# A change to a kernel

A Trainium2 kernel in Tile. Each change is traced through the code before it is run; then its result is given, and at the end why.

## The inputs

From the reference program:

~~~python
D_MODEL = 1024
BATCH = 1
SEQ = 1024
DEPTH = 2
PLE_DIM = 256
D_FF = 4 * D_MODEL
N_EVEN = (DEPTH + 1) // 2
N_ODD = DEPTH // 2
EPS = 1e-6
DIFF_DH = 64
DIFF_HEADS = D_MODEL // 256
DIFF_WIDTH = DIFF_HEADS * 2 * DIFF_DH
SWA_DH = 64
SWA_WIDTH = D_MODEL - DIFF_WIDTH
SWA_HEADS = SWA_WIDTH // SWA_DH
DILATED_CONFIGS = ((128, 1), (512, 4), (2048, 16))
Q_BLOCK = 128
SSM_GROUP_CH = 16
SSM_STATE = 64
SSM_WIDTH = D_MODEL // 2
SSM_GROUPS = SSM_WIDTH // SSM_GROUP_CH
CONV_WIDTH = D_MODEL - SSM_WIDTH
CONV_K = 3
EVEN_IN = 3 * DIFF_WIDTH + 3 * SWA_WIDTH
ODD_IN = SSM_WIDTH + 3 * CONV_WIDTH
kernel_name = 'hybrid_diffattn_dilated_s5_shortconv_trunk'
~~~

The reference program's inputs, by name, type and shape:

~~~text
x: float32 [1, 1024, 1024]
p: float32 [2, 1, 1024, 256]
norm_mix: float32 [2, 1024]
norm_mlp: float32 [2, 1024]
norm_ple: float32 [2, 1024]
w_mlp_in: float32 [2, 1024, 4096]
w_mlp_out: float32 [2, 4096, 1024]
w_ple_proj: float32 [2, 256, 1024]
w_ple_gate: float32 [2, 1024, 1024]
attn_w_in: float32 [1, 1024, 3072]
attn_w_out: float32 [1, 1024, 1024]
diff_lq1: float32 [1, 64]
diff_lk1: float32 [1, 64]
diff_lq2: float32 [1, 64]
diff_lk2: float32 [1, 64]
diff_sub_gain: float32 [1, 128]
rc_w_in: float32 [1, 1024, 2048]
rc_w_out: float32 [1, 1024, 1024]
ssm_lambda_re: float32 [1, 32, 64]
ssm_lambda_im: float32 [1, 32, 64]
ssm_log_dt: float32 [1, 32]
ssm_b_re: float32 [1, 32, 64, 16]
ssm_b_im: float32 [1, 32, 64, 16]
ssm_c_re: float32 [1, 32, 16, 64]
ssm_c_im: float32 [1, 32, 16, 64]
ssm_d: float32 [1, 32, 16]
ssm_w_glu: float32 [1, 512, 512]
conv_w: float32 [1, 3, 512]
norm_final: float32 [1024]
~~~

## The kernel

This version passes the check below. Parts that the changes do not touch are left out, as marked.

~~~python
# ... lines 1 to 6 stand in the diff
from contextlib import ExitStack
F32 = mybir.dt.float32
F32R = mybir.dt.float32r
BF16 = mybir.dt.bfloat16
I32 = mybir.dt.int32
AF = mybir.ActivationFunctionType
# ... lines 13 to 15 left out
LEFT, RIGHT = "left", "right"
P = 128
T = 1024
H = 512
D = 1024
KB = D // P
FB = 32
EPS = 1e-6
NEG = -1e30
class Weave:
    def __init__(self, fill, ratio):
        self.fill, self.ratio = fill, ratio
        self.lanes = {}
        self.now = self.main = self.filled = 0.0
    def add(self, lane, wait, f):
        self.lanes.setdefault(lane, []).append((self.now + wait, f))
    def fill_one(self):
        c = next(self.fill, None)
        if c is None:
            return False
        self.now += c
        self.filled += c
        return True
    def drain(self, until):
        while not until():
            heads = sorted((l[0][0], n) for n, l in self.lanes.items() if l)
            due = heads and heads[0][0] <= self.now
            if (not due or self.filled < self.main) and self.fill_one():
                continue
            lane = heads[0][1]
            _, f = self.lanes[lane].pop(0)
            t0 = self.now
            c = f()
            self.now = t0 + c
            self.main += c * self.ratio
    def finish(self):
        while self.fill_one():
            pass
class Trunk:
    def __init__(self, tc, A):
# ... lines 56 to 62 stand in the diff
        self.nc.vector.tensor_tensor(out, full, hi.bitcast(F32), ALU.subtract)
    def wtile(self, src, keep=None):
        raw = self.wp.tile([P, 1024], F32, tag="wr", bufs=2, name="wr")
        self.nc.sync.dma_start(raw, src)
        pool, n = (keep, KB - 3) if keep else (self.wp, 3)
        h = pool.tile([P, 1024], F32R, tag="wh", bufs=n, name="wh")
        l = pool.tile([P, 1024], F32R, tag="wl", bufs=n, name="wl")
        self.hi(h, raw)
        self.post(("a", 1024))
        self.weng.tensor_tensor(l, raw, h.bitcast(F32), ALU.subtract)
        return h, l
    def mm3(self, ps, L, R, first, last):
        mm = self.nc.tensor.matmul
        mm(ps, L[0], R[0], start=first, stop=False)
        mm(ps, L[0], R[1], start=False, stop=False)
        mm(ps, L[1], R[0], start=False, stop=last)
    def bank(self, w=H):
        pool = self.mp
        if self.mx is not None:
            pool = self.mp if self.bn % 8 < 2 else self.mx
            self.bn += 1
        t = pool.tile([P, 512], F32, tag="mm", name="mm")
        return t[:, :w]
    def stat_add(self, acc, h, first, pool):
        nc = self.nc
        if first:
            nc.scalar.activation(acc, h, AF.Square)
        else:
# ... lines 91 to 97 stand in the diff
        self.hi(ah, acc)
        self.lo(al, acc, ah)
        def sums(ps):
            nc.tensor.matmul(ps, self.ones, ah, start=True, stop=False)
            nc.tensor.matmul(ps, self.ones, al, start=False, stop=True)
        return self.rstd_of(sums, pool, width, tags2, bank or self.bank)
    def rstd_sum(self, accs, pool, width, tags, bank=None):
        def sums(ps):
            for a in accs:
                self.nc.tensor.matmul(ps, self.ones.bitcast(F32), a, start=a is accs[0], stop=a is accs[-1])
        return self.rstd_of(sums, pool, width, tags, bank or self.bank)
    def rstd_of(self, sums, pool, width, tags2, bank):
        nc = self.nc
        def fin(out, n_mean, eps, eng=nc.vector):
            ps = bank(width)
            sums(ps)
            v = pool.tile([P, width], F32, tag=tags2[0], bufs=tags2[2], name="rs_v")
            t = pool.tile([P, width], F32, tag=tags2[1], bufs=tags2[2], name="rs_t")
            nc.vector.tensor_scalar(v, ps, 1.0 / n_mean, eps, ALU.mult, ALU.add)
            nc.scalar.activation(t, v, AF.Ln)
            nc.scalar.activation(out, t, AF.Exp, scale=-0.5)
            eng.tensor_tensor(t, out, out, ALU.mult)
            if eng is nc.vector:
                eng.scalar_tensor_tensor(t, t, -0.5, v, ALU.mult, ALU.mult)
                eng.scalar_tensor_tensor(out, t, 1.5, out, ALU.add, ALU.mult)
            else:
                eng.tensor_tensor(t, t, v, ALU.mult)
                eng.tensor_scalar(t, t, -0.5, 1.5, ALU.mult, ALU.add)
# ... lines 126 to 132 stand in the diff
        self.hi(a, h, scale=g)
        self.nc.vector.scalar_tensor_tensor(b, h, g, a.bitcast(F32), ALU.mult, ALU.subtract)
        return a, b
    def gain(self, i, k):
        return self.gains[:, i * KB + k : i * KB + k + 1]
    def run(self):
        tc, nc, A = self.tc, self.nc, self.A
        pool = tc.tile_pool
        with pool(name="w", bufs=1, side=LEFT) as self.wp, \
# ... lines 142 to 150 left out
            xp = nxt.enter_context(pool(name="xs0", bufs=1, side=LEFT))
            for l in range(2):
                if l == 0:
                    self.attention(xp)
                with pool(name=f"md{l}", bufs=6, space=PSUM, reuse_waits="tile") as self.mx, ExitStack() as rs:
                    self.bn = 0
                    if l == 1:
                        self.recurrent(xp)
                    xq = rs.enter_context(pool(name=f"xq{l}", bufs=1, side=RIGHT, reuse_waits="tile"))
                    hs = ExitStack()
                    hp = hs.enter_context(pool(name=f"h{l}", bufs=1, side=RIGHT, reuse_waits="tile"))
                    self.ss = ExitStack()
                    sp = self.ss.enter_context(pool(name=f"st{l}", bufs=1, side=RIGHT, reuse_waits="tile"))
                    h, xs, st = self.out_proj(l, xp, hp, xq, sp)
                    nxt.close()
                    with pool(name=f"hid{l}", bufs=1, side=LEFT, reuse_waits="tile") as dp:
                        xs, st = self.mlp(l, h, xs, st, dp, hp, xq)
                    hs.close()
                    nxt = ExitStack()
                    xp = nxt.enter_context(pool(name=f"xs{l + 1}", bufs=1, side=LEFT, reuse_waits="tile"))
                    tp = rs.enter_context(pool(name=f"pl{l}", bufs=1, side=RIGHT, reuse_waits="tile"))
                    if l == 0:
                        self.ple(l, xs, st, tp, xp)
                    else:
                        self.ple_last(xs, st, tp, xp)
# ... lines 176 to 179 left out
    def consts(self):
        nc, A, cp = self.nc, self.A, self.cp
# ... lines 182 to 185 left out
        self.ones = cp.tile([P, P], F32R, name="ones")
        self.hi(self.ones, o)
        self.gains = cp.tile([P, 7 * KB], F32, name="gains")
        nc.sync.dma_start(self.gains, A["gains"])
    def dram(self):
        dp = self.dp
        self.y_d = [[dp.tile([P, T], F32, name=f"y{k}{s}") for s in "hl"] for k in range(KB)]
        self.pp_d = [[dp.tile([P, T], F32, name=f"pp{l}{m}") for m in range(KB)] for l in range(2)]
        self.s5_d = [[dp.tile([P, 512], F32, name=f"s5_{q}_{j}") for j in range(8)] for q in range(8)]
# ... lines 195 to 197 left out
    def chains(self, jobs, kbs):
        ps = [self.bank() for _ in jobs]
        for k in kbs:
            for (w, xs, col, n), b in zip(jobs, ps):
                s = slice(n * H, n * H + H)
                wk = col(k)
                self.mm3(b, (wk[0], wk[1]), (xs[k][0][:, s], xs[k][1][:, s]), k == kbs[0], k == kbs[-1])
# ... lines 205 to 208 left out
    def blocks(self, src, xs, count, kbs, out, lead=2, split=None, pre=()):
        m = 0
        while m < count:
            g = lead if m == 0 else 1
            ws = [pre[m + j] if m + j < len(pre) else self.wtile(src[m + j]) for j in range(g)]
            if m == 0 and split:
                jobs = [(w, self.cols(w), n, self.bank()) for w in ws for n in range(2)]
                for part in (kbs[:split], kbs[split:]):
                    for w, col, n, b in jobs:
                        s = slice(n * H, n * H + H)
                        for k in part:
                            self.mm3(b, col(k), (xs[k][0][:, s], xs[k][1][:, s]), k == kbs[0], k == kbs[-1])
                for j, (_, _, n, b) in enumerate(jobs):
                    out(j // 2, n, b)
                m += g
                continue
            jobs = [(w, xs, self.cols(w), n) for w in ws for n in range(2)]
# ... lines 226 to 228 left out
            else:
                for j, b in enumerate(self.chains(jobs, kbs)):
                    out(m + j // 2, j % 2, b)
            m += g
    def stats_new(self, acc, sq):
        return {"acc": None, "at": acc, "sq": sq}
    def stat_block(self, st, h):
        nc = self.nc
        if st["acc"] is None:
            st["acc"] = st["at"][0].tile([P, T], F32, tag=st["at"][1], bufs=st["at"][2], name="acc")
            nc.scalar.activation(st["acc"], h, AF.Square)
        else:
            sq = st["sq"][0].tile([P, T], F32, tag=st["sq"][1], bufs=st["sq"][2], name="sq")
            nc.scalar.activation(sq, h, AF.Square)
            nc.vector.tensor_tensor(st["acc"], st["acc"], sq, ALU.add)
    def rstd_full(self, st, rp, pool, n_z=4):
        r = rp.tile([P, T], F32, tag="rstd", bufs=1, name="rstd")
        hs = [slice(0, H), slice(H, T)]
# ... lines 247 to 255 left out
    def out_proj(self, l, xp, hp, xq, sp):
        nc, A = self.nc, self.A
# ... lines 258 to 268 left out
        h, xs, st = {}, [], self.stats_new((sp, "acc", 1), (sp, "sq", 1) if l == 0 else (xp, "rstd", 1))
# ... lines 270 to 281 left out
        nc, A = self.nc, self.A
# ... lines 283 to 328 left out
        nc, A = self.nc, self.A
        hn, nxs, st, ld, rs = {}, [], self.stats_new((xp, "rstd", 1), (tp, "sq", 1)), {}, []
# ... lines 331 to 352 left out
        self.st1, self.xs = st, nxs
    def ple_last(self, xs, st0, tp, wp):
        nc, A = self.nc, self.A
        ws, r, last, sq = {}, [], [], []
# ... lines 357 to 371 left out
        for t0, n in ((0, 512), (512, 256), (768, 256)):
            s = slice(t0, t0 + n)
            hn, acc = [], tp.tile([P, H], F32, tag="acc", bufs=2, name="acc")[:, :n]
            done, gate = {}, {}
# ... lines 376 to 386 left out
            def add(m):
# ... lines 388 to 392 left out
                else:
                    sq.append(tp.tile([P, H], F32, tag="sq", bufs=3, name="sq")[:, :n])
# ... lines 395 to 399 left out
            pps = []
            for m in range(KB):
                pps.append(tp.tile([P, H], F32, tag="pp", bufs=3, name="pp")[:, :n])
# ... lines 403 to 479 left out
        nc, A, tc = self.nc, self.A, self.tc
# ... lines 481 to 487 left out
                return pr.tile([P, G], dt, name="tiny", tag="tiny", bufs=13)
# ... lines 489 to 571 left out
    def s5_quad(self, q, pr, pw, rv, cr, ci, rot, sgn, nsgn):
        nc, A = self.nc, self.A
# ... lines 574 to 609 left out
        ct, st = big("ct"), big("st")
# ... lines 611 to 613 left out
        for j in range(7):
# ... lines 615 to 617 left out
            lo, hi = slice(0, n), slice(n, 2 * n)
# ... lines 619 to 627 left out
        def later():
# ... lines 629 to 632 left out
            kp = self.bank()
# ... lines 634 to 650 left out
        tc, nc, A = self.tc, self.nc, self.A
# ... lines 652 to 684 left out
    def rc_run(self):
        nc, A, ap = self.nc, self.A, self.ap
        v = nc.vector
        zt = lambda n="z": ap.tile([P, H], F32, name=n, tag="z", bufs=10)
        state = {}
        def load(q):
            state[q] = [ap.tile([P, 512], F32R if j < 6 else F32, name=f"s{j}", tag=f"s{j}", bufs=2) for j in range(8)]
# ... lines 692 to 694 left out
        self.rT = self.cp.tile([P, 8], F32, name="rT1")
        def rt():
            ps = self.bank(8)
            for t in range(8):
                nc.tensor.matmul(ps[:, t : t + 1], self.st1["acc"][:, t * P : t * P + P], self.ones[:, 0:1].bitcast(F32), start=True, stop=True)
# ... lines 700 to 707 left out
        def uproj(sb, outer=False):
# ... lines 709 to 711 left out
            def mm(ps, t, k):
# ... lines 713 to 738 left out
        def conv(cb):
# ... lines 740 to 765 left out
            for n in range(2):
                o = n * H
                acc = zt("cacc")
# ... lines 769 to 777 left out
        def fillers():
            yield from uproj(1)
            state["u1"] = True
            for cb in range(4):
                yield from conv(cb)
        load(0)
        for _ in uproj(0, True):
            pass
# ... lines 786 to 789 left out
        def quad(q):
            box = {}
            def f_t():
# ... lines 793 to 795 left out
                ps = self.bank()
# ... lines 797 to 800 left out
                self.hi(box["u"][0], ps)
                self.lo(box["u"][1], ps, box["u"][0])
                wv.add("s", 3.6, f_s)
                return 0.43
            def f_s():
                Mh, Ml, Gh, Gl, Ch, Cl, ct, st = state[q]
                uh, ul = box["u"]
                ps = self.bank()
                for g in range(4):
                    c = slice(g * P, g * P + P)
                    self.mm3(ps[:, c], (Gh[:, c], Gl[:, c]), (uh[:, c], ul[:, c]), True, True)
                S, t2 = zt("S"), zt("t2")
                tp, bt = slice(0, 64), slice(64, 128)
                v.tensor_tensor(S, ps, ct, ALU.mult)
                v.tensor_tensor(t2[tp], ps[bt], st[bt], ALU.mult)
                v.tensor_tensor(t2[bt], ps[tp], st[tp], ALU.mult)
                v.tensor_tensor(S, S, t2, ALU.add)
                X = zt("X")
                for g in range(4):
                    c = slice(g * P, g * P + P)
                    v.tensor_tensor_scan(X[:, c], self.dec[:, 4 * q + g : 4 * q + g + 1].to_broadcast([P, P]), S[:, c], 0.0, ALU.mult, ALU.add)
                t3, Y = zt("t3"), zt("Y")
                k3 = lambda a, r=slice(0, P): a[r].rearrange("p (g k) -> p g k", g=4)[:, :, 0:127]
                y3 = Y.rearrange("p (g k) -> p g k", g=4)
                v.memset(y3[:, :, 0:1], 0.0)
                v.tensor_tensor(k3(t3, tp), k3(X, bt), k3(st, bt), ALU.mult)
                v.tensor_tensor(k3(t3, bt), k3(X, tp), k3(st, tp), ALU.mult)
                v.tensor_tensor(k3(X), k3(X), k3(ct), ALU.mult)
                v.tensor_tensor(y3[:, :, 1:128], k3(X), k3(t3), ALU.subtract)
                box["x"] = [ap.tile([P, H], F32R, name="xc", tag=t, bufs=2) for t in ("xch", "xcl")]
                self.hi(box["x"][0], Y)
                self.lo(box["x"][1], Y, box["x"][0])
                wv.add("y", 14.5, f_y)
                return 1.27
            def f_y():
                Mh, Ml, Gh, Gl, Ch, Cl, ct, st = state.pop(q)
                uh, ul = box["u"]
                xh, xl = box["x"]
                ps = self.bank()
                for g in range(4):
                    c = slice(g * P, g * P + P)
                    self.mm3(ps[:, c], (uh[:, c], ul[:, c]), (Mh[:, c], Ml[:, c]), True, False)
                    self.mm3(ps[:, c], (xh[:, c], xl[:, c]), (Ch[:, c], Cl[:, c]), False, True)
                if q % 2 == 0:
                    state["Y"] = ap.tile([P, T], F32, name="Ya", tag="Ya", bufs=1)
                Ya = state["Y"]
                o = Ya.rearrange("p (t h g c) -> p h g t c", t=8, h=2, c=16)[:, q % 2]
                nc.scalar.copy(o, ps.rearrange("p (g t c) -> p g t c", g=4, c=16))
# ... lines 849 to 851 left out
            def f_g():
                Ya, b = state["Y"], q // 2
                for n in range(2):
                    ps = self.bank()
# ... lines 856 to 859 left out
                    nc.scalar.activation(a, ps, AF.Square)
                    v.tensor_scalar(a, a, 0.044715, 1.0, ALU.mult, ALU.add)
                    v.tensor_tensor(c, a, ps, ALU.mult)
                    nc.scalar.activation(c, c, AF.Sigmoid, scale=2.0 * math.sqrt(2.0 / math.pi))
                    v.tensor_tensor(c, c, ps, ALU.mult)
                    gh, gl = [ap.tile([P, H], F32R, name="gg", tag="z", bufs=10) for _ in range(2)]
                    self.hi(gh, c)
                    self.lo(gl, c, gh)
                    s = slice(n * H, n * H + H)
# ... lines 869 to 872 left out
        for q in range(8):
            if q == 4:
                while "u1" not in state:
# ... lines 876 to 878 left out
        wv.drain(lambda: not any(wv.lanes.values()))
        wv.finish()
    def attention(self, xp):
        tc, nc, A = self.tc, self.nc, self.A
# ... lines 883 to 928 stand in the diff
        yield 0.0
        for m in range(KB):
            if m == 2:
                w2 = self.wtile(A["w_pp"][2 * l + 1])
            ww = w if m < 4 else w2
            for n in range(2):
                s = slice(n * H, (n + 1) * H)
                b = self.bank()
                for k in range(2):
                    c = slice(k * 512 + (m % 4) * P, k * 512 + (m % 4) * P + P)
# ... lines 939 to 957 stand in the diff
        e = cp.tile([P, 2], F32, name="lexp")
        nc.scalar.activation(e, s, AF.Exp)
        self.nlam = cp.tile([P, 1], F32, name="nlam")
        lam_init = 0.8 - 0.6 * math.exp(-0.3 * 0)
        nc.vector.tensor_tensor(self.nlam, e[:, 1:2], e[:, 0:1], ALU.subtract)
# ... lines 963 to 966 left out
    def qk_out(self, i, which, n, ps):
        nc, ap = self.nc, self.ap
        d = self.qkt.setdefault(i, {})
        if which not in d:
            d[which] = [ap.tile([P, T], F32R, name=f"{which}{c}", tag=f"{which}{c}", bufs=2) for c in range(2)]
# ... lines 972 to 984 stand in the diff
            dst = d[which][c]
            nc.sync.dma_start(dst[me, t].bitcast(F32), h[me].bitcast(F32))
            nc.sync.dma_start(dst[ot, t].bitcast(F32), (h if which == "q" else l)[me].bitcast(F32))
    def qk(self, i):
        w1 = self.wtile(self.A["w_in0"][2 * i + 1])
        yield 0.0
        for which in "kq":
            w = w1
            for n in range(2):
                if n and which == "k":
                    w1 = self.wtile(self.A["w_in0"][2 * i])
                ps = self.bank()
                for k in range(KB):
                    c, s = slice(k * P, k * P + P), slice(n * H, n * H + H)
                    self.mm3(ps, (w[0][:, c], w[1][:, c]), (self.xs[k][0][:, s], self.xs[k][1][:, s]), k == 0, k == KB - 1)
                    if k < KB - 1:
# ... lines 1001 to 1021 stand in the diff
                c = slice((k % 4) * 256, (k % 4) * 256 + 256)
                s = slice(tb * P, tb * P + P)
# ... lines 1024 to 1053 stand in the diff
                next(gens[n])
        def step():
            while state["n"] < len(fill):
                n = state["n"]
                prime(n)
                if not may(fill[n]):
                    return None
                c = next(gens[n], None)
                if c is not None:
                    prime(n + 1)
                    return c
                done.add(fill[n])
                state["n"] += 1
            return None
        steps = [(i, qp) for i in range(8) for qp in range(4)]
        ratio = [1.3, 1.3, 1.3, 1.2, 1.1, 1.1, 1.1, 1.1]
# ... lines 1070 to 1076 stand in the diff
                at = max(at + 0.13, free[e]) + (0.1 + n / 1200 if e == "a" else 0.07 + n / 960)
                free[e] = at
            return at
        def urgent(at, *chain):
            for e, n in chain:
                c = 0.1 + n / 1200 if e == "a" else 0.07 + n / 960
                at = max(at + 0.13, min(free[e], at + 0.13 + HW)) + c
                free[e] = max(free[e] + c, at)
# ... lines 1085 to 1091 stand in the diff
            t["now"] += c
            t["fill"] += c
            return True
        def run_one(lane):
            due, i, f = lanes[lane].pop(0)
            t["now"] = max(t["now"], due())
            c = f()
            t["now"] += c
            t["main"] += c * ratio[i]
        def s_task(u):
            i, c, qb, st = u
            w = (qb + 1) * P
            def when():
                if t["maps"] == self.n_maps or ("qk", i) not in done:
                    return None
                return banks["S"][0 if w <= 512 else 1]
            def f():
                cost = self.emit_s(u, live)
                t["maps"] += 1
                at = t["now"]
                for n in range(0, w, 512):
                    k = min(512, w - n)
                    at += 2 * k / 2400
                    e = post(at, ("d", k))
                    take("S", e)
                e = post(e, ("a", w))
                if i < 4 and c:
                    self.combine(u, live)
                    t["maps"] -= 1
                    e = post(e, ("d", 1), ("d", 1), ("d", w))
                if c or i >= 4:
                    sdone[st, c, qb] = e + 0.13
                if qb == 7 and c:
                    state["s"] = i + 1
                return cost
            return when, i, f
        def t_tasks(st, c):
            i, qp = st
            box = {}
# ... lines 1131 to 1137 stand in the diff
                    if kp == 0:
                        box["maps"] = [live.pop((i, c or 0, qb)) for qb in (2 * qp, 2 * qp + 1)]
                    u = self.trans(box["maps"], qp, kp)
                    wd = 384 if kp == qp else 512
                    at = urgent(t["now"] + 0.43, ("a", wd), ("d", wd)) + 0.13
                    take("tp", at)
                    t["th"] += 1
                    lanes["pv"].append(((lambda: max(at, banks["o"][0] if kp == 0 else 0.0)), i, mk_pv(kp, u)))
                    if kp == qp:
# ... lines 1147 to 1149 left out
            def mk_pv(kp, u):
                def f():
                    if kp == 0:
                        box["o"] = self.o_half()
                    self.pvu(i, c or 0, qp, kp, u, box["o"])
                    t["th"] -= 1
                    cost = 0.64 if i < 4 else 0.43
                    if kp == qp:
# ... lines 1158 to 1169 stand in the diff
                        if qp == 3 and c != 0:
                            state["pv"] = i
                    return cost
                return f
            return [mk_t(kp) for kp in range(qp + 1)]
        def add_u(e, i, f):
            def u():
                nxt = f()
                at = t["now"] + 0.25
                if nxt:
                    at = post(at, *[("d", 2)] * 3, ("a", 2), ("a", 2), *[("d", 2)] * 4)
                    add_u(at, i, nxt)
                else:
                    at = post(at, ("d", 256))
                    post(at, ("a", 256), ("d", 256))
                take("S", at)
                return 0.25
            lanes["u"].append(((lambda: max(e + 0.13, banks["S"][0])), i, u))
        for st in steps:
            lanes["s"] += [s_task(u) for u in self.s_units(st)]
# ... lines 1190 to 1195 stand in the diff
            if (lane is None or t["fill"] < t["main"] - 2.0) and fill_step():
                continue
# ... lines 1198 to 1212 stand in the diff
        return [(i, c, qb, st) for qb in qbs for c in range(2)] if i < 4 else [(i, c, qb, st) for c in range(2) for qb in qbs]
    def emit_s(self, u, live):
        nc, ap = self.nc, self.ap
        i, c, qb, st = u
        if live.setdefault("tab", -1) < i // 4:
            live["tab"] = i // 4
            self.tab = ap.tile([P, T], F32, name="tab", tag="tab", bufs=1)
            nc.sync.dma_start(self.tab, self.A["tab"][i // 4])
        qk = self.qkt[i]
        w = (qb + 1) * P
        q = slice(qb * P, qb * P + P)
        me = slice(64 * c, 64 * c + 64)
        pt = ap.tile([P, T], F32, name="p", tag="p", bufs=self.n_maps)
        m = 3e38
        for n in range((w + 511) // 512):
            k = slice(n * 512, min(w, n * 512 + 512))
            S = self.sp.tile([P, 512], F32, name="S", tag="S")[:, : k.stop - k.start]
            nc.tensor.matmul(S, qk["q"][c][:, q], qk["k"][c][:, k], start=True, stop=False)
            nc.tensor.matmul(S, qk["ql"][me, q], qk["k"][c][me, k], start=False, stop=True)
            m2 = ap.tile([P, 1], F32, name="m", tag="m", bufs=6)
            nc.vector.tensor_tensor_reduce(pt[:, k], S, self.tab[:, T - w + k.start : T - w + k.stop], -0.125, m, ALU.add, ALU.min, m2)
            m = m2
        if c == 0 and qb % 2 == 0:
            live[st, "den"] = ap.tile([P, 4], F32, name="den", tag="den", bufs=6)
        den = live[st, "den"][:, 2 * (qb % 2) + c : 2 * (qb % 2) + c + 1]
        nc.scalar.activation(pt[:, :w], pt[:, :w], AF.Exp, bias=m, scale=-1.0, accum_out=den)
        live[i, c, qb] = pt
        return max(0.21, w * 0.00084)
    def combine(self, u, live):
        nc = self.nc
        i, c, qb, st = u
        w = (qb + 1) * P
        d0, d1 = [live[st, "den"][:, 2 * (qb % 2) + j : 2 * (qb % 2) + j + 1] for j in range(2)]
        p0, p1 = live[i, 0, qb], live.pop((i, 1, qb))
# ... lines 1247 to 1250 left out
    def trans(self, maps, qp, kp):
        nc, ap = self.nc, self.ap
        tps = self.tp.tile([P, 512], F32, name="tp", tag="tp", bufs=2)
        spans = []
        for kb in (2 * kp, 2 * kp + 1):
            off = (kb % 2) * 256
            js = (0, 1) if 2 * qp >= kb else (1,)
            for n, j in enumerate(js):
# ... lines 1259 to 1266 stand in the diff
        return th, tl, spans
    def pvu(self, i, c, qp, kp, unit, o):
        nc = self.nc
        th, tl, spans = unit
        for kb, off, n in spans:
            q = slice(off, off + n)
            oq = o[:, 256 - n : 256]
            first, fin = kb == 0, kb == 2 * qp + 1
            v = self.vt[i // 2, kb]
            if i < 4:
                h0 = (i % 2) * 256
                self.mm3(oq, (v[:, h0 : h0 + 128], v[:, h0 + 128 : h0 + 256]), (th[:, q], tl[:, q]), first, fin)
            else:
                h0 = ((i % 2) * 2 + c) * 128
                vv = v[:, h0 : h0 + 128]
                nc.tensor.matmul(oq, vv, th[:, q], start=first, stop=False)
                nc.tensor.matmul(oq, vv, tl[:, q], start=False, stop=fin)
    def out_a(self, st, o, live):
        nc, ap = self.nc, self.ap
# ... lines 1286 to 1295 stand in the diff
                nc.tensor.matmul(ps[:, j : j + 1], sq[:, j * P : j * P + P], self.ones[:, 0:1].bitcast(F32), start=True, stop=True)
            rd, x, y, f = tiny("rd"), tiny("vx"), tiny("vy"), tiny("vf")
            v.reciprocal(rd, den)
            v.tensor_tensor(x, ps[:, 0:2], rd, ALU.mult)
            v.tensor_tensor(x, x, rd, ALU.mult)
            v.tensor_scalar(x, x, 1.0 / P, 1e-5, ALU.mult, ALU.add)
            nc.scalar.activation(y, x, AF.Ln)
            nc.scalar.activation(f, y, AF.Exp, scale=-0.5)
            v.tensor_tensor(y, f, f, ALU.mult)
            v.scalar_tensor_tensor(y, y, -0.5, x, ALU.mult, ALU.mult)
            v.scalar_tensor_tensor(f, y, 1.5, f, ALU.add, ALU.mult)
# ... lines 1307 to 1313 stand in the diff
        return sums
    def out_b(self, st, c, o, live):
# ... lines 1316 to 1332 stand in the diff
            v.tensor_tensor(y, y, ps, ALU.mult)
            self.y_out(st, y)
        return scale
    def spread(self, fs):
        ps = self.sp.tile([P, 512], F32, name="S", tag="S")[:, :256]
        for j, f in enumerate(fs):
            self.nc.tensor.matmul(ps[:, j * P : j * P + P], f, self.ident, start=True, stop=True)
        return ps
    def y_out(self, st, y):
# ... lines 1342 to 1345 left out
        self.hi(yh, y)
        self.lo(yl, y, yh)
        s = slice(qp * 256, qp * 256 + 256)
# ... lines 1349 to 1353 left out
def host(I):
# ... lines 1355 to 1357 left out
    A = {}
    A["xT"] = c(f("x")[0].T).reshape(KB, P, T)
# ... lines 1360 to 1363 left out
    qk = []
    for i in range(8):
        q0 = (0 if i < 4 else 1536) + (i % 4) * P
        qk += [w[:, q0 : q0 + P], w[:, q0 + 512 : q0 + 512 + P]]
    A["w_in0"] = c(np.stack([mtiles(b)[0] for b in qk]))
    v = []
    for vc in range(4):
        v0 = (1024 if vc < 2 else 2560) + (vc % 2) * 256
        v.append(w[:, v0 : v0 + 256].reshape(2, 4, P, 256).transpose(0, 2, 1, 3).reshape(2, P, 1024))
# ... lines 1373 to 1376 left out
    tb = np.where((d >= 0) & (cnt > 0), 8.0 * np.log(np.maximum(cnt, 1)), NEG)
    A["tab"] = np.stack([ta, tb]).astype(np.float32)
# ... lines 1379 to 1384 left out
    gb, gc, xt = [mtiles(w[:, 512 + j * 512 : 1024 + j * 512]) for j in range(3)]
    A["w_c"] = c(np.stack([x[j] for j in range(4) for x in (gc, xt, gb)]))
# ... lines 1387 to 1395 left out
    A["sgn"] = np.concatenate([-np.ones((64, 1)), np.ones((64, 1))]).astype(np.float32)
# ... lines 1397 to 1400 left out
    A["lqk"] = c(np.broadcast_to(l, (P, 256)))
    A["sub_gain"] = c(f("diff_sub_gain")[0].reshape(P, 1))
    return A
def kernel(**inputs):
# ... lines 1405 to 1409 left out
    A = {n: nc.dram_tensor(n, a.shape, mybir.dt.from_np(a.dtype), kind="ExternalInput").ap() for n, a in arrays.items()}
# ... lines 1411 to 1414 left out
    y = got.reshape(D, 8, P).transpose(2, 1, 0).reshape(1, T, D)
    return np.ascontiguousarray(y)
~~~

## The check

Each version is built for the chip and then run in the instruction-level simulator with its race detector on. The run must end, and the outputs must be finite and agree with the reference within bounds. A version can fail by a data race, a semaphore race, a deadlock, NaN or inf, wrong values, a read of memory that it has not written, or a refusal by the build. The simulator fills memory that was never written with NaN and refuses most reads of bytes that still belong to an earlier tile. Tile gives a tile its slot at its first write; tiles of one tag take their slots in the order in which the code first writes them, while other ready work may be reordered; a deadlock over slots is found when the kernel is built. The race detector takes semaphore waits and drains, with what follows from them, as order. Queue order serves between TensorE's matmuls and transposes, except in the row-tile case below; on another engine it does not order a compute instruction's write after an earlier compute instruction's read, whatever the distance. It also counts as data races, when nothing orders them, two engines on one PSUM bank and 32-partition quadrant, reads included; two matmuls from different row tiles of one tiling mode into one bank and quadrant; and two Pool instructions in which different Q7 cores both read or both write the same 16 partitions, the cores being counted from each operand's start partition. A wait on an engine's compute instruction covers its earlier compute instructions. Most reads of SBUF or PSUM bytes last written under another tensor's name are refused, padding included.

## Change 1, to the kernel above

~~~diff
--- before.py
+++ after.py
@@ -1,6 +1,6 @@
 import math
-PRIO=('pv','u','t','s');HW=0.6;NM=7
-EPSW=0.0
+PRIO=('t','pv','s','u');HW=0.6;NM=6;TH=2;PP0=1;YB=1
+EPSW=-0.3
 import concourse.bass as bass
 import concourse.tile as tile
 from concourse import mybir
@@ -56,7 +56,8 @@
         self.tc, self.nc, self.A = tc, tc.nc, A
         self.mx = None
         self.n_maps = NM
-        self.post = lambda *chain: None
+        self.post = self.chained = lambda *chain: None
+        self.new = False
     def hi(self, out, in_, scale=1.0):
         self.nc.scalar.activation(out, in_, AF.Copy, scale=scale)
     def lo(self, out, full, hi):
@@ -91,7 +92,7 @@
             sq = pool.tile([P, acc.shape[1]], F32, tag="p", bufs=self.n_maps, name="sq")
             nc.scalar.activation(sq, h, AF.Square)
             nc.vector.tensor_tensor(acc, acc, sq, ALU.add)
-    def rstd_split(self, acc, pool, width, tags, tags2=("z", "z", 3), bank=None):
+    def rstd_split(self, acc, pool, width, tags, tags2=("z", "z", 4), bank=None):
         nc = self.nc
         ah = pool.tile([P, width], F32R, tag=tags[0], bufs=tags[2], name="rs_a")
         al = pool.tile([P, width], F32R, tag=tags[1], bufs=tags[2], name="rs_b")
@@ -126,7 +127,7 @@
                 eng.tensor_tensor(out, t, out, ALU.mult)
         return fin
     def rstd(self, out, acc, pool, width, n_mean, eps):
-        self.rstd_split(acc, pool, width, ("th", "tl", 2))(out, n_mean, eps)
+        self.rstd_split(acc, pool, width, ("th", "tl", TH))(out, n_mean, eps)
     def xsplit(self, h, g, xp):
         a = xp.tile([P, T], F32R, tag="xh", bufs=KB, name="xh")
         b = xp.tile([P, T], F32R, tag="xl", bufs=KB, name="xl")
@@ -883,46 +884,77 @@
         with tc.tile_pool(name="at", bufs=1, side=RIGHT) as self.ap, \
              tc.tile_pool(name="sps", bufs=3, space=PSUM) as self.sp, \
              tc.tile_pool(name="tps", bufs=1, space=PSUM) as self.tp:
-            self.at_start(xp)
+            self.o2, self.on = None, 0
+            v0 = self.at_start(xp)
             self.weng = nc.gpsimd
-            self.at_run()
+            self.at_run(v0)
             self.weng = nc.vector
     def at_start(self, xp):
         nc, A, ap = self.nc, self.A, self.ap
-        pps = self.ple_proj(0, ["p"] * 4)
-        for _ in range(12):
-            next(pps)
-        hs = [slice(0, H), slice(H, T)]
-        xt = [ap.tile([P, T], F32, name="x", tag=("q0", "q1", "k0", "k1")[k % 4], bufs=2) for k in range(KB)]
-        acc = [ap.tile([P, H], F32, name="acc", tag="p", bufs=self.n_maps) for s in hs]
-        for n, s in enumerate(hs):
-            for k in range(KB):
-                nc.sync.dma_start(xt[k][:, s], A["xT"][k][:, s])
-                self.stat_add(acc[n], xt[k][:, s], k == 0, ap)
-        self.w0 = {x: self.wtile(self.A["w_in0"][x == "k"]) for x in "qk"}
-        r = ap.tile([P, T], F32, name="rstd", tag="p", bufs=self.n_maps)
+        v = nc.vector
+        w = {}
         self.xs = [[xp.tile([P, T], F32R, tag=t, bufs=KB, name=t) for t in ("xh", "xl")] for k in range(KB)]
-        for n, s in enumerate(hs):
-            for _ in range(10):
-                next(pps, None)
-            self.rstd(r[:, s], acc[n], ap, H, D, EPS)
-            for k in range(KB):
-                x = xt[k][:, s]
-                nc.vector.scalar_tensor_tensor(x, x, self.gain(0, k), r[:, s], ALU.mult, ALU.mult)
-                self.hi(self.xs[k][0][:, s], x)
-                self.lo(self.xs[k][1][:, s], x, self.xs[k][0][:, s])
-        for _ in pps:
-            pass
+        ps = {(x, n): (self.sp.tile([P, 512], F32, name="S", tag="S") if x == "k" else self.tp.tile([P, 512], F32, name="tp", tag="tp", bufs=2))
+              for x in "kq" for n in range(2)}
+        acc = [ap.tile([P, T], F32, name="acc", tag="p", bufs=self.n_maps) for _ in range(2)]
+        sq = [None, None]
+        for k in range(KB):
+            x = ap.tile([P, T], F32, name="x", tag=("q0", "q1", "k0", "k1")[k % 4], bufs=2)
+            if k == 0:
+                w["k"] = self.wtile(A["w_in0"][1])
+            nc.sync.dma_start(x, A["xT"][k])
+            if k == 0:
+                w["q"] = self.wtile(A["w_in0"][0])
+            self.hi(self.xs[k][0], x, scale=self.gain(0, k))
+            v.scalar_tensor_tensor(self.xs[k][1], x, self.gain(0, k), self.xs[k][0].bitcast(F32), ALU.mult, ALU.subtract)
+            if k < 2:
+                nc.scalar.activation(acc[k], x, AF.Square)
+            else:
+                sq = ap.tile([P, T], F32, name="sq", tag="p", bufs=self.n_maps)
+                nc.scalar.activation(sq, x, AF.Square)
+                (nc.gpsimd if k % 2 else v).tensor_tensor(acc[k % 2], acc[k % 2], sq, ALU.add)
+            c = slice(k * P, k * P + P)
+            for y in "kq":
+                for n in range(2):
+                    s = slice(n * H, n * H + H)
+                    self.mm3(ps[y, n], (w[y][0][:, c], w[y][1][:, c]), (self.xs[k][0][:, s], self.xs[k][1][:, s]), k == 0, k == KB - 1)
         self.lam()
-    def ple_proj(self, l, tags):
+        self.r0 = ap.tile([P, T], F32, name="rstd", tag="rstd", bufs=1)
+        self.rT0 = ap.tile([P, 8], F32, name="rT", tag="rT", bufs=1)
+        self.qkt, self.vt = {}, {}
+        v0 = self.vproj(0)
+        next(v0)
+        for _ in range(8):
+            next(v0)
+        self.rstd_tokens(self.rT0, acc, ap, lambda w: self.sp.tile([P, 512], F32, name="S", tag="S")[:, :w])
+        for n in range(2):
+            s = slice(n * H, n * H + H)
+            self.rstd_sum([a[:, s] for a in acc], ap, H, ("z", "z", 4), lambda w: self.o_half(H))(self.r0[:, s], D, EPS)
+            for y in "kq":
+                self.qk_out(0, y, n, ps[y, n])
+        return v0
+    def rstd_tokens(self, out, accs, pool, bank):
+        nc = self.nc
+        v = nc.vector
+        ps = bank(8)
+        for t in range(8):
+            for a in accs:
+                nc.tensor.matmul(ps[:, t : t + 1], a[:, t * P : t * P + P], self.ones[:, 0:1].bitcast(F32), start=a is accs[0], stop=a is accs[-1])
+        x, y = [pool.tile([P, 8], F32, name="rt", tag="rt", bufs=2) for j in range(2)]
+        v.tensor_scalar(x, ps, 1.0 / D, EPS, ALU.mult, ALU.add)
+        nc.scalar.activation(y, x, AF.Ln)
+        nc.scalar.activation(out, y, AF.Exp, scale=-0.5)
+        v.tensor_tensor(y, out, out, ALU.mult)
+        v.scalar_tensor_tensor(y, y, -0.5, x, ALU.mult, ALU.mult)
+        v.scalar_tensor_tensor(out, y, 1.5, out, ALU.add, ALU.mult)
+    def ple_proj(self, l):
         nc, A, ap = self.nc, self.A, self.ap
         ps = []
         w = self.wtile(A["w_pp"][2 * l])
         for k in range(2):
             raw = self.wp.tile([P, T], F32, tag="wr", bufs=2, name="praw")
             nc.sync.dma_start(raw, A["pT"][l, k])
-            h = ap.tile([P, T], F32R, tag=tags[2 * k], bufs=self.n_maps if tags[0] == "p" else 2, name="ph")
-            lo = ap.tile([P, T], F32R, tag=tags[2 * k + 1], bufs=self.n_maps if tags[0] == "p" else 2, name="pl")
+            h, lo = [ap.tile([P, T], F32R, tag=t + str(k), bufs=2, name="ph") for t in "qk"]
             self.hi(h, raw)
             self.lo(lo, raw, h)
             ps.append((h, lo))
@@ -939,19 +971,20 @@
                     self.mm3(b, (ww[0][:, c], ww[1][:, c]), (ps[k][0][:, s], ps[k][1][:, s]), k == 0, k == 1)
                     if k == 0:
                         yield 0.65
-                t = ap.tile([P, H], F32, name="ppo", tag="z", bufs=3)
+                t = ap.tile([P, H], F32, name="ppo", tag="z", bufs=4)
                 if n:
                     nc.vector.tensor_copy(t, b)
                 else:
                     nc.scalar.copy(t, b)
+                self.chained(("d" if n else "a", H))
                 nc.sync.dma_start(self.pp_d[l][m][:, s], t)
                 yield 0.65
     def lam(self):
         nc, A, cp = self.nc, self.A, self.cp
-        l = self.ap.tile([P, 4 * 64], F32, name="lqk", tag="z", bufs=3)
+        l = self.ap.tile([P, 4 * 64], F32, name="lqk", tag="z", bufs=4)
         nc.sync.dma_start(l, A["lqk"])
         s = cp.tile([P, 2], F32, name="lsum")
-        j = self.ap.tile([P, 64], F32, name="ljunk", tag="z", bufs=3)
+        j = self.ap.tile([P, 64], F32, name="ljunk", tag="z", bufs=4)
         for c in range(2):
             nc.vector.tensor_tensor_reduce(j, l[:, c * 128 : c * 128 + 64], l[:, c * 128 + 64 : c * 128 + 128], 1.0, 0.0,
                                            ALU.mult, ALU.add, s[:, c : c + 1])
@@ -972,13 +1005,16 @@
             if which == "q":
                 d["ql"] = ap.tile([P, T], F32R, name="ql", tag="ql", bufs=2)
         t = slice(n * H, (n + 1) * H)
-        h = ap.tile([P, H], F32R, name="zh", tag="z", bufs=3)
-        self.hi(h, ps)
+        z = ap.tile([P, H], F32, name="z", tag="z", bufs=4)
+        nc.vector.tensor_tensor(z, ps, self.r0[:, t], ALU.mult)
+        h = ap.tile([P, H], F32R, name="zh", tag="z", bufs=4)
+        self.hi(h, z)
         if which == "q":
             l = d["ql"][:, t]
         else:
-            l = ap.tile([P, H], F32R, name="zl", tag="z", bufs=3)
-        self.lo(l, ps, h)
+            l = ap.tile([P, H], F32R, name="zl", tag="z", bufs=4)
+        self.lo(l, z, h)
+        self.chained(("d", H))
         self.post(("a", H), ("d", H))
         for c in range(2):
             me, ot = slice(64 * c, 64 * c + 64), slice(64 - 64 * c, 128 - 64 * c)
@@ -1001,21 +1037,10 @@
                         yield 0.65
                 self.qk_out(i, which, n, ps)
                 yield 0.65
-    def qk_first(self):
-        w = self.w0
-        for n in range(2):
-            ps = [self.bank() for _ in "qk"]
-            for k in range(KB):
-                for x, b in zip("qk", ps):
-                    c, s = slice(k * P, k * P + P), slice(n * H, n * H + H)
-                    self.mm3(b, (w[x][0][:, c], w[x][1][:, c]), (self.xs[k][0][:, s], self.xs[k][1][:, s]), k == 0, k == KB - 1)
-            for x, b in zip("qk", ps):
-                self.qk_out(0, x, n, b)
     def vproj(self, vc):
         nc, ap = self.nc, self.ap
         w = [self.wtile(self.A["w_v0"][2 * vc + j]) for j in range(2)]
         yield 0.0
-        nh = 2 if vc < 2 else 4
         for tb in range(8):
             ps = self.bank(256)
             for k in range(KB):
@@ -1024,30 +1049,39 @@
                 self.mm3(ps, (self.xs[k][0][:, s], self.xs[k][1][:, s]), (w[k // 4][0][:, c], w[k // 4][1][:, c]), k == 0, k == KB - 1)
                 if k % 2 and k < KB - 1:
                     yield 0.65
-            v = ap.tile([P, 512], F32R, name="v", tag="v", bufs=8)
-            v4 = v.rearrange("p (h s d) -> p h s d", h=nh, s=2)
-            p3 = ps.rearrange("p (h d) -> p h d", h=nh)
-            self.hi(v4[:, :, 0, :], p3)
-            self.lo(v4[:, :, 1, :], p3, v4[:, :, 0, :])
-            self.post(("a", 256), ("d", 256))
-            self.vt[vc, tb] = v
+            if vc == 0 and tb == 0:
+                ps0 = ps
+                yield 0.65
+                continue
+            if vc == 0 and tb == 1:
+                yield 0.65
+                self.v_out(vc, 0, ps0)
+            self.v_out(vc, tb, ps)
             yield 0.65
-    def at_run(self):
+    def v_out(self, vc, tb, ps):
+        nc = self.nc
+        nh = 2 if vc < 2 else 4
+        v = self.ap.tile([P, 512], F32R, name="v", tag="v", bufs=8)
+        v4 = v.rearrange("p (h s d) -> p h s d", h=nh, s=2)
+        p3 = ps.rearrange("p (h d) -> p h d", h=nh)
+        rt = self.rT0[:, tb : tb + 1]
+        self.hi(v4[:, :, 0, :], p3, scale=rt)
+        nc.vector.scalar_tensor_tensor(v4[:, :, 1, :], p3, rt, v4[:, :, 0, :].bitcast(F32), ALU.mult, ALU.subtract)
+        self.chained(("a", 256), ("d", 256))
+        self.vt[vc, tb] = v
+    def at_run(self, v0):
         ap, nc = self.ap, self.nc
-        self.qkt, self.vt = {}, {}
-        self.o2, self.on = None, 0
-        self.qk_first()
         fill = [("v", 0)]
         for i in range(1, 8):
-            fill += [("qk", i)] + ([("v", i // 2)] if i % 2 == 0 else [])
+            fill += [("qk", i)] + ([("v", i // 2)] if i % 2 == 0 else []) + ([("pp", 0)] if i == PP0 else [])
         fill += [("pp", 1)]
-        made = {"qk": self.qk, "v": self.vproj, "pp": lambda l: self.ple_proj(l, ["q0", "q1", "k0", "k1"])}
-        gens, done = {}, {("qk", 0)}
+        made = {"qk": self.qk, "v": self.vproj, "pp": self.ple_proj}
+        gens, done = {0: v0}, {("qk", 0)}
         state = {"n": 0, "s": 0, "pv": -1}
         def may(f):
             if f[0] == "v":
                 return state["pv"] >= 2 * f[1] - 1
-            return state["s"] >= (f[1] - 1 if f[0] == "qk" else 7)
+            return state["s"] >= (f[1] - 1 if f[0] == "qk" else 7 if f[1] else PP0)
         def prime(n):
             if n < len(fill) and n not in gens and (fill[n][0] != "pp" or may(fill[n])):
                 gens[n] = made[fill[n][0]](fill[n][1])
@@ -1070,7 +1104,7 @@
         lanes = {x: [] for x in ("pv", "u", "t", "s")}
         t = {"now": 0.0, "main": 0.0, "fill": 0.0, "maps": 0, "th": 0, "o": 0.0}
         free = {"a": 0.0, "d": 0.0}
-        banks = {"S": [0.0] * 3, "tp": [0.0] * 2, "o": [0.0] * 2}
+        banks = {"S": [0.0] * 3, "tp": [0.0] * 2, "o": [0.0], "mm": [0.0] * 2}
         live, sdone = {}, {}
         def post(at, *chain):
             for e, n in chain:
@@ -1085,7 +1119,15 @@
             return at
         def take(ring, end):
             banks[ring] = banks[ring][1:] + [end]
-        def fill_step():
+        def chained(*chain):
+            take("mm", post(t["now"] + 0.65, *chain))
+            self.new = True
+        def fill_due():
+            return banks["mm"][0] if self.new else 0.0
+        def fill_step(force=False):
+            if not force and fill_due() > t["now"]:
+                return False
+            self.new = False
             c = step()
             if c is None:
                 return False
@@ -1131,7 +1173,7 @@
             def mk_t(kp):
                 def when():
                     e = sdone.get((st, 1 if c is None else c, 2 * qp + 1))
-                    if e is None or (i // 2, 2 * kp + 1) not in self.vt or t["th"] == 2:
+                    if e is None or (i // 2, 2 * kp + 1) not in self.vt or t["th"] == TH:
                         return None
                     return max(banks["tp"][0], e if kp == 0 else 0.0)
                 def f():
@@ -1158,12 +1200,12 @@
                         at = t["now"] + cost
                         if i < 4:
                             sq = self.out_a(st, box["o"], live)
-                            e = post(at, ("a", 256), ("a", 256))
+                            e = urgent(at, ("a", 256), ("a", 256))
                             take("o", e)
                             add_u(e, i, sq)
                         else:
                             bc = self.out_b(st, c, box["o"], live)
-                            e = post(at, ("a", 256), ("d", 256))
+                            e = urgent(at, ("a", 256), ("d", 256))
                             take("o", e)
                             if c:
                                 add_u(e, i, bc)
@@ -1190,6 +1232,7 @@
             for c in (None,) if st[0] < 4 else (0, 1):
                 lanes["t"] += t_tasks(st, c)
         self.post = lambda *chain: post(t["now"], *chain)
+        self.chained = chained
         while any(lanes.values()):
             due = {x: lanes[x][0][0]() if lanes[x] else None for x in lanes}
             lane = next((x for x in PRIO if due[x] is not None and due[x] <= t["now"] + EPSW), None)
@@ -1198,15 +1241,17 @@
             if lane is None:
                 due = {x: lanes[x][0][0]() if lanes[x] else None for x in lanes}
                 lane = min((x for x in lanes if due[x] is not None), key=lambda x: due[x])
+                if fill_due() < due[lane] and fill_step(True):
+                    continue
             run_one(lane)
-        self.post = lambda *chain: None
+        self.post = self.chained = lambda *chain: None
         while step() is not None:
             pass
-    def o_half(self):
+    def o_half(self, w=256):
         if self.o2 is None:
             self.o2 = self.tp.tile([P, 512], F32, name="o", tag="o", bufs=1)
         self.on ^= 1
-        return self.o2[:, self.on * 256 : self.on * 256 + 256]
+        return self.o2[:, :w] if w > 256 else self.o2[:, self.on * 256 : self.on * 256 + 256]
     def s_units(self, st):
         i, qp = st
         qbs = (2 * qp, 2 * qp + 1)
@@ -1259,8 +1304,8 @@
                 nc.tensor.transpose(tps[:, off + n * P : off + n * P + P], maps[j][:, kb * P : kb * P + P], self.ident)
             spans.append((kb, off, len(js) * P))
         wd = 384 if kp == qp else 512
-        th = ap.tile([P, 512], F32R, name="th", tag="th", bufs=2)
-        tl = ap.tile([P, 512], F32R, name="tl", tag="tl", bufs=2)
+        th = ap.tile([P, 512], F32R, name="th", tag="th", bufs=TH)
+        tl = ap.tile([P, 512], F32R, name="tl", tag="tl", bufs=TH)
         with self.tc.high_priority():
             self.hi(th[:, :wd], tps[:, :wd])
             self.lo(tl[:, :wd], tps[:, :wd], th[:, :wd])
@@ -1286,10 +1331,11 @@
         v = nc.vector
         den = live.pop((st, "den")).rearrange("p (q c) -> p q c", c=2)[:, :, 0]
         ob = ap.tile([P, 256], F32, name="ob", tag="ob", bufs=2)
-        nc.scalar.copy(ob, o)
-        sq = ap.tile([P, 256], F32, name="sq2", tag="z", bufs=3)
-        nc.scalar.activation(sq, o, AF.Square)
-        tiny = lambda n: ap.tile([P, 2], F32, name=n, tag="tiny", bufs=8)
+        sq = ap.tile([P, 256], F32, name="sq2", tag="z", bufs=4)
+        with self.tc.high_priority():
+            nc.scalar.copy(ob, o)
+            nc.scalar.activation(sq, o, AF.Square)
+        tiny = lambda n: ap.tile([P, 2], F32, name=n, tag="tiny", bufs=6)
         def sums():
             ps = self.sp.tile([P, 512], F32, name="S", tag="S")
             for j in range(2):
@@ -1307,7 +1353,7 @@
             v.tensor_tensor(f, f, rd, ALU.mult)
             def scale():
                 ps = self.spread([f[:, j : j + 1].to_broadcast([P, P]) for j in range(2)])
-                y = ap.tile([P, 256], F32, name="y", tag="y", bufs=2)
+                y = ap.tile([P, 256], F32, name="y", tag="y", bufs=YB)
                 v.scalar_tensor_tensor(y, ob, self.sg, ps, ALU.mult, ALU.mult)
                 self.y_out(st, y)
             return scale
@@ -1316,17 +1362,18 @@
         nc, ap = self.nc, self.ap
         v = nc.vector
         if c == 0:
-            live[st, "y"] = ap.tile([P, 256], F32, name="y", tag="y", bufs=2)
+            live[st, "y"] = ap.tile([P, 256], F32, name="y", tag="y", bufs=YB)
         y = live[st, "y"]
-        t = ap.tile([64, 256], F32, name="of", tag="ob", bufs=2)
-        nc.scalar.copy(t, o[64:128])
-        v.tensor_tensor(y[64 * c : 64 * c + 64], o[0:64], t, ALU.add)
+        with self.tc.high_priority():
+            t = ap.tile([64, 256], F32, name="of", tag="ob", bufs=2)
+            nc.scalar.copy(t, o[64:128])
+            v.tensor_tensor(y[64 * c : 64 * c + 64], o[0:64], t, ALU.add)
         if c == 0:
             return None
         den = live.pop((st, "den"))
         live.pop((st, "y"))
         v.reciprocal(den, den)
-        d = ap.tile([P, 256], F32, name="rden", tag="rden", bufs=1)
+        d = ap.tile([P, 256], F32, name="rden", tag="ob", bufs=2)
         nc.scalar.copy(d.rearrange("p (q d) -> p q d", d=64), den.unsqueeze(2).to_broadcast([P, 4, 64]))
         def scale():
             ps = self.spread([d[:, j * P : j * P + P] for j in range(2)])
~~~

### Trace

1. Hunks in order.
- Header: `PRIO` puts `u` last, `NM` 7→6, `EPSW=-0.3`, new `TH=2`, `PP0=1`, `YB=1`.
- `__init__`: `self.chained`, `self.new`.
- `rstd_split`/`rstd`: z count 4, `TH`.
- `attention`/`at_start`: normalisation moves behind the projections. The first q/k use two S and two tp banks; `r0`, `rT0` are new; v0 is started early.
- `rstd_tokens`: new, one column per token block.
- `ple_proj`: inputs in tags q0, k0, q1, k1.
- `qk_out`: multiplies by `r0`. `v_out`: scales by `rT0`.
- `at_run`: pp 0 becomes filler; a ring "mm" gates the filler.
- `o_half(w)`, `out_a`, `out_b`: tags z, ob, y, tiny; high priority.

2. Algebra. Old `xs` held x·g·r; new `xs` holds x·g. q and k rows are features with tokens on the free axis, so `ps * self.r0[:, t]` with r0 equal on all partitions restores r. In v, tokens are partitions, so `rT0[:, tb:tb+1]` restores it. `acc[0]` sums squares of even k and `acc[1]` of odd k; both enter `rstd_sum` and `rstd_tokens`. k=0,1 write acc directly, k=2..7 add. Each x meets exactly one accumulator.

3. PSUM in `at_start`. The pool has S×3, tp×2, o×1 and the mm ring, here 2 as `banks["mm"]` says: 8 banks. First writes: k,n=0 and k,n=1 take S0, S1; q takes both tp. `mm3` starts at k==0 and stops at k==7, one group per bank. `rstd_tokens` takes S2; o_half(H) takes the o bank. v0: tb=0 takes one mm bank, tb=1 the other. No ring is asked for a slot whose holder has yet to be read by later code.

4. Is `rT0` read before it is written? First `next(v0)` stops at 0.0. The eight others: tb=0 yields at k=1,3,5, then at `continue` (4); tb=1 yields three times, then at `if vc == 0 and tb == 1: yield 0.65` (8). So `v_out(vc, 0, ps0)` runs only at the next resume, after `self.rstd_tokens(self.rT0, ...)`. `at_run` resumes it through `gens = {0: v0}`, and `prime(0)` skips an existing key.

5. `rstd_tokens` puts eight groups in one bank. The skill's PSUM page says a start clears the written bits of the whole bank in the quadrants. For t=0: start with acc[0], stop with acc[1], then t=1 starts. Column 0 is complete by then and only loses bits, not data. Groups never interleave, so the sums stand. Operands are SBUF fp32, output [128,1].

6. Operand legality. `self.hi(v4[:, :, 0, :], p3, scale=rt)` is a per-partition scale, the form `xsplit` already needs. The following `scalar_tensor_tensor` has one PSUM tensor, one SBUF tensor and an SBUF scalar: one PSUM input, which VectorE permits. `tensor_tensor(z, ps, r0)` likewise. The Pool add on `acc[1]` touches SBUF only; core k reads and writes its own 16 partitions on all operands, so Pool cores never cross.

7. o2 reuse. Both calls of `o_half(H)` return the full bank of one tile; the second sums overwrite what VectorE read in the first fin. It is the same tile, so Tile orders write after read. Two toggles return `on` to 0. Later pvu groups start with their own start flag, and the readers are in the tile's history.

8. Tags q0..k1, two slots each. Eight x tiles fill them; all their readers stand in the loop. qk 0 follows, then qk 1, then pp 0. `may` for pp 0 asks `state["s"] >= 1`, set when head 0's last score is emitted, so qk 0's slot has no later reader. qk 2 writes its tiles after pp 0's generator ended, so it gets pp's slot while qk 1 is live. If pp 0 is primed during qk 1, head 0's slot and the other still cover both. Weight tiles: a fourth `wh` waits only for matmuls that do not need it.

9. Space, in bytes: p −4096, z +2048, rstd +4096, rden −1024, y −1024, tiny −64 (32 each), rT +32, rt +64. Net +32. Visible new total: w 8192+12288+12288, xs 65536, and attention 32768+8192+16384+24576+8192+8192+4096+4096+2048+1024+672, giving 208544. Against about 212,800 that leaves about 4,300 for constants and the left-out `yh`/`yl` lines. The constants seen (ones, ident, gains, smalls) are about 1.4 KiB. The deciding tile lines are left out; growth of 32 bytes is no refusal that the printed lines show.

10. Does z deadlock? `sq2` lives until `sums`, emitted later in lane u. qk_out for k needs z, h, l together: three of four slots. One sq2 pending fits; two make l wait for `sums`. One way to a cycle is S tiles of the next head emitted before those sums. Between the k output and the next head's scores stand sixteen-odd filler yields of the q chains, about 10 µs, in which u falls due. Not closed by a single line, but remote.

11. `YB=1` and rden in ob. For i≥4 the next strip's c=0 writes y, and must wait for the previous `scale`, possibly emitted later since u ranks last. `scale` needs `den`, `d`, one S slot. S is held up if score tiles emitted in between wait for p slots. `if t["maps"] == self.n_maps` stops scores without a freed map, so three blocked S tiles need several trans of later strips before `scale`. Lane u is taken whenever t, pv and s are not 0.3 µs overdue, and s stops at six maps. ob: t0, t1, d; t0' and t1' wait at worst on `d`, so on the same scale. Possible, not shown.

12. `min(...)` would raise if every lane's due were None while the filler is refused. `fill_due` is the older of two mm ends, posted a whole chain (at least 2.6 µs) earlier, except after the first double `v_out`, when score units are available. No such state was found.

13. tiny with 6: `sums` needs rd, x, y, f. With two earlier f alive it is exactly 6; ob's two slots keep more from being normal.

14. Weighing. Algebra, written-before-read and bank conflicts close. The remaining exposure is a slot deadlock through the low rank of u (steps 10 and 11), then the tight space. The riskiest new access is `v_out` reading `rT0`, closed by the extra `yield 0.65` before `self.v_out(vc, 0, ps0)`. The forecast is that it passes.

Verdict before the run: it passes the check (chance of passing: 69 in 100).

### Result

The version passed the check.

## Why change 1 passed

A near version read memory that it had not written, or went out of bounds:

~~~text
RuntimeError: Attempt to read data for sbuf tensor rT_406 (id: 55) accessed memory that's uninitialized
~~~

From that version to this one:

~~~diff
--- before.py
+++ after.py
@@ -1042,5 +1042,4 @@
         w = [self.wtile(self.A["w_v0"][2 * vc + j]) for j in range(2)]
         yield 0.0
-        nh = 2 if vc < 2 else 4
         for tb in range(8):
             ps = self.bank(256)
@@ -1051,13 +1050,24 @@
                 if k % 2 and k < KB - 1:
                     yield 0.65
-            v = ap.tile([P, 512], F32R, name="v", tag="v", bufs=8)
-            v4 = v.rearrange("p (h s d) -> p h s d", h=nh, s=2)
-            p3 = ps.rearrange("p (h d) -> p h d", h=nh)
-            rt = self.rT0[:, tb : tb + 1]
-            self.hi(v4[:, :, 0, :], p3, scale=rt)
-            nc.vector.scalar_tensor_tensor(v4[:, :, 1, :], p3, rt, v4[:, :, 0, :].bitcast(F32), ALU.mult, ALU.subtract)
-            self.chained(("a", 256), ("d", 256))
-            self.vt[vc, tb] = v
+            if vc == 0 and tb == 0:
+                ps0 = ps
+                yield 0.65
+                continue
+            if vc == 0 and tb == 1:
+                yield 0.65
+                self.v_out(vc, 0, ps0)
+            self.v_out(vc, tb, ps)
             yield 0.65
+    def v_out(self, vc, tb, ps):
+        nc = self.nc
+        nh = 2 if vc < 2 else 4
+        v = self.ap.tile([P, 512], F32R, name="v", tag="v", bufs=8)
+        v4 = v.rearrange("p (h s d) -> p h s d", h=nh, s=2)
+        p3 = ps.rearrange("p (h d) -> p h d", h=nh)
+        rt = self.rT0[:, tb : tb + 1]
+        self.hi(v4[:, :, 0, :], p3, scale=rt)
+        nc.vector.scalar_tensor_tensor(v4[:, :, 1, :], p3, rt, v4[:, :, 0, :].bitcast(F32), ALU.mult, ALU.subtract)
+        self.chained(("a", 256), ("d", 256))
+        self.vt[vc, tb] = v
     def at_run(self, v0):
         ap, nc = self.ap, self.nc
~~~

The place most easily broken is the early start of `v0`. `at_start` advances it before `self.rstd_tokens(self.rT0, ...)` writes `rT0`, and `v_out` scales by that tile.

The first `next(v0)` stops at `yield 0.0`. The loop `for _ in range(8)` then uses three yields at k=1, 3, 5 and the one before `continue` for tb=0, and three more for tb=1. The eighth stops at the `yield 0.65` under `if vc == 0 and tb == 1`. So `self.v_out(vc, 0, ps0)` and the tb=1 output are traced only at the ninth resume, made from `at_run`, after `rstd_tokens`.

In the near version the output stood directly in the tb loop. The diff to this version leaves `at_start` alone, so the same eight resumes ran. The fourth traced `self.hi(v4[:, :, 0, :], p3, scale=rt)` for tb=0 and the eighth did so for tb=1, both before any write of `rT0`. With no earlier write, no dependency could hold the read back. The message names `rT_406`, the name of that tile, as uninitialized; that the tb=0 read raised it is likely.

The deciding rule, that a read of memory not yet written can fail the check, comes from the check and the message.

On a chip. No chip run of this version is shown, and a pass in the simulator leaves that open.

The trace in hindsight. The forecast was right. Step 4 decided it: its count of four plus four yields is correct and names the access that broke in the near version.

Step 12 is false in "a whole chain (at least 2.6 µs) earlier": a `ple_proj` chain has two yields of 0.65, so 1.3 µs. The 2.6 holds for the four yields of a `vproj` chain. Step 11 is also false in "Lane u is taken whenever t, pv and s are not 0.3 µs overdue": u must itself be 0.3 µs overdue or have the earliest due, and `fill_step()` can go before it.

Step 9's sums recount to 32 and 208544, but its headroom rests on left-out lines. Step 3's eight banks take the mm count from `banks["mm"]`. Step 10's "remote" and step 11's "Possible, not shown" were guesses; the pass settles that the build found no slot deadlock, no lack of space and no empty `min` for this schedule.

To carry over. When a generator is started before the tile that its output stage reads is written, count its resumes by hand and check that the last early one stops before that read.
